# A change to a kernel

A Trainium2 kernel in raw Bass. Each change is traced through the code before it is run; then its result is given, and at the end why.

## The inputs

From the reference program:

~~~python
D_MODEL = 1024
BATCH = 1
SEQ = 256
DEPTH = 2
MEM_LEN = 256
D_FF = 2816
LN_EPS = 1e-5
RMS_EPS = 1e-6
ROPE_THETA = 10000.0
DEEPNORM_ALPHA = (2 * DEPTH) ** 0.25
DEEPNORM_BETA = (8 * DEPTH) ** -0.25
Q_BLOCK = 128
NEG_INF = -1e30
N_BRANCHES = 4
GMLP_CHUNK = 128
GMLP_GROUPS = 4
GMLP_WIDTH = 512
GMLP_GROUP_DIM = GMLP_WIDTH // GMLP_GROUPS
CONV_WIDTH = 512
CONV_K = 3
MLA_HEADS = 8
MLA_Q_RANK = 256
MLA_KV_RANK = 128
MLA_NOPE = 64
MLA_ROPE = 32
MLA_V = 64
NSA_HEADS = 8
NSA_KV_GROUPS = 2
NSA_HPG = NSA_HEADS // NSA_KV_GROUPS
NSA_DIM = 64
NSA_KV_WIDTH = NSA_KV_GROUPS * NSA_DIM
CMP_BLOCK = 32
CMP_STRIDE = 16
SLC_BLOCK = 64
SLC_TOPK = 8
WINDOW = 512
XATTN_HEADS = 4
XATTN_DIM = 128
IN_SPLITS = (GMLP_WIDTH, GMLP_WIDTH,
             CONV_WIDTH, CONV_WIDTH, CONV_WIDTH,
             MLA_Q_RANK, MLA_KV_RANK, MLA_ROPE,
             NSA_HEADS * NSA_DIM) + (NSA_KV_WIDTH,) * 6 + (NSA_HEADS * 3,) + (D_MODEL,) * N_BRANCHES
IN_WIDTH = sum(IN_SPLITS)
def setup_inputs(seed=0):
    out = dict(first_inputs(seed))
    for name, value in second_inputs(seed + 1).items():
        if name != "x":
            out[name + "_2"] = value
    return out
def setup_inputs(seed=0):
    import zlib
    import numpy as np
    out = dict(_drawn_inputs(seed))
    spreads = {}
    factors = {'b_in': 5.232,
     'gmlp_ln_g': 8.0,
     'gmlp_ln_b': 8.0,
     'gmlp_bs': 8.0,
     'mla_qnorm_g': 8.0,
     'mla_kvnorm_g': 8.0,
     'nsa_pe_k': 25.384,
     'nsa_pe_v': 8.0,
     'ple_norm_2': 14.339,
     'gla_gate_bias_2': 3.507,
     'gla_head_norm_2': 3.908,
     'lru_conv_b_2': 3.083,
     'lru_ba_2': 64.0,
     'lru_bx_2': 42.167,
     'hgrn_lb_logits_2': 8.0,
     'hgrn_head_norm_2': 2.842}
    for name, (base, spread) in spreads.items():
        noise = np.random.default_rng([zlib.crc32(name.encode()), seed]).standard_normal(out[name].shape)
        drawn = base * np.exp(spread * noise) if base else spread * noise
        out[name] = __import__('jax').numpy.asarray(drawn.astype(out[name].dtype))
    for name, factor in factors.items():
        out[name] = (out[name] * factor).astype(out[name].dtype)
    return out
~~~

## The kernel

This version passes the check below. Parts that the changes do not touch are left out, as marked.

~~~python
from contextlib import ExitStack
import numpy as np
import concourse.bass as bass
from concourse import mybir
P = 128
F32 = mybir.dt.float32
F32R = mybir.dt.float32r
BF16 = mybir.dt.bfloat16
ACT = mybir.ActivationFunctionType
ALU = mybir.AluOpType
AX = mybir.AxisListType
D = 1024
T = 256
DC = D // P
TT = T // P
FF = 2816
FC = FF // P
DEPTH = 2
ALPHA = float((2 * DEPTH) ** 0.25)
LN_EPS, RMS_EPS = 1e-5, 1e-6
N_CMP, CMP = 15, 16
NEG = -1e30
Z_QL, Z_KVL, Z_V, Z_KC, Z_VC, Z_MISC, Z_KS, Z_KW, Z_VS, Z_VW, Z_Q = 0, 2, 3, 7, 8, 9, 10, 11, 12, 13, 14
# ... lines 24 to 31 stand in the diff
         "rot_kc", "vc_rows", "rot_q0", "rot_q1", "rot_q2", "rot_q3", "place", "cs0", "cs1", "cs2", "cs3", "cmp_t",
         "mix0", "mix1", "mix2", "mix3"]
ASIDE_GLA = ["gate", "kt", "kv0", "kv1", "o0", "o1", "ss0", "ss1"]
ASIDE_HGRN = ["kt0", "kt1", "kv0a", "kv0b", "kt2", "kt3", "kv1a", "kv1b", "o0", "kv2a", "kv2b", "o1", "ss0", "kv3a", "kv3b",
              "ss1", "o2", "ss2", "o3", "ss3"]
def aside_number(stage, name):
    if stage == "gla":
        return DEPTH * len(ASIDE) + ASIDE_GLA.index(name)
    if stage == "hgrn":
        return DEPTH * len(ASIDE) + len(ASIDE_GLA) + ASIDE_HGRN.index(name)
    return stage * len(ASIDE) + ASIDE.index(name)
def z_chunk(base, c):
    return base + c + (UP_CHUNKS if c > Z_UP else 0)
def mixer0_chunks():
    return dict(lr=0, k=1, xr=3, xg=7, q=11, g=13)
def count_blocks():
    ffn = 3 * FC
    first = (2 * ffn + Z_N + 3 + Z_GATES + 4 * 4 + DC
             + 4 + 4 + 4 + 4)
    second = 2 * ffn + DC + 2
    mix0 = 17 + 4 + 1 + DC
    mix1 = 8 + 8 + 8 + 8 + DC
    return DEPTH * first + DEPTH * second + mix0 + mix1
def column_plan():
    plan, at = {}, 0
    sizes = []
    for l in range(DEPTH):
        sizes += [(f"ln{i}_{k}{l}", DC) for i in range(1, 5) for k in "gb"]
        sizes += [(f"b_in{l}", Z_N + Z_GATES), (f"gln_g{l}", 4), (f"gln_b{l}", 4), (f"conv{l}", 12),
                  (f"qn{l}", 2), (f"kvn{l}", 1), (f"pe_k{l}", 32), (f"pe_v{l}", 32)]
        sizes += [(f"ffn_g{l}_{i}", DC) for i in range(2)] + [(f"mix_g{l}", DC), (f"ple_g{l}", DC),
                                                              (f"lb{l}", DC)]
    sizes += [("final_g", DC), ("gate_up", 256), ("gate_b", 2), ("gla_hn", 1), ("lconv", 16), ("lconv_b", 4),
              ("lru_ba", 4), ("lru_bx", 4), ("lam", 4), ("hg_hn", 1)]
    for name, n in sizes:
        plan[name] = (at, n)
        at += n
    return plan, at
def table_plan():
    plan, at = {}, 0
    for name, n in [("ones", P), ("ident", P), ("perm64", P), ("place", P), ("tri", P), ("sel16", P),
                    ("vmask", 4 * P), ("cos64", T), ("sin64", T), ("tqe", T), ("tqo", T), ("reset", T),
                    ("ccos", CMP), ("csin", CMP), ("valid", 2 * CMP)]:
        plan[name] = (at, n)
        at += n
    return plan, at
def tables():
    plan, n = table_plan()
    out = np.zeros((P, n), np.float32)
    def put(name, a):
        a = np.asarray(a, np.float32).reshape(a.shape[0], -1)
        out[:a.shape[0], plan[name][0]:plan[name][0] + plan[name][1]] = a
    p = np.arange(P)
    def angles(pos, dim):
        inv = (np.float32(10000.0) ** (-(np.arange(0, dim, 2, dtype=np.float32) / dim))).astype(np.float32)
        a = (pos.astype(np.float32)[:, None] * inv[None, :]).astype(np.float32)
        c, s = np.cos(a).T, np.sin(a).T
        return np.concatenate([c, c]), np.concatenate([-s, s])
    put("ones", np.ones((P, P)))
    put("ident", np.eye(P))
    put("perm64", (p[:, None] // 64 == p[None] // 64) & ((p[:, None] + 32) % 64 == p[None] % 64))
    put("place", p[:64, None] % 32 == p[None] % 32)
    put("tri", p[:, None] <= p[None])
    put("sel16", p[:CMP, None] == p[None] % CMP)
    vm = np.zeros((P, 4, 2, 64))
    for h in range(8):
        vm[h * CMP:h * CMP + N_CMP, h % 4, h // 4] = 1
    put("vmask", vm)
    c, s = angles(np.arange(T), 64)
    put("cos64", np.concatenate([c, c]))
    put("sin64", np.concatenate([s, s]))
    c, s = angles(np.arange(T), 32)
    one = np.ones((64, T))
    put("tqe", np.concatenate([one, c, s]))
    put("tqo", np.concatenate([c, s, one]))
    put("reset", np.broadcast_to(np.arange(T) % 64 != 0, (P, T)))
    ends = np.arange(N_CMP) * 16 + 31
    c, s = angles(ends, 64)
    pad = np.zeros((64, 1))
    c, s = np.concatenate([c, pad], 1), np.concatenate([s, pad], 1)
    put("ccos", np.concatenate([c, c]))
    put("csin", np.concatenate([s, s]))
    q = p[:, None] + P * np.arange(TT)[None]
    valid = np.zeros((P, TT, CMP))
    valid[:, :, :N_CMP] = ends[None, None] <= q[:, :, None]
    put("valid", valid)
    after = (p[None] > p[:, None]) * NEG
    masks = np.zeros((P, 2 * T), np.float32)
    masks[:, 0:3 * P] = np.concatenate([after, 0 * after, after], 1)
    masks[:, 3 * P:] = np.repeat(((1 - valid) * NEG)[:, :, None], 4, 2).reshape(P, -1)
    return out, masks
class Tally:
    def __init__(self):
        self.n, self.it, self.per = {}, None, {}
    def value(self, key):
        v = self.n.get(key, 0)
        return v if self.it is None else self.it * self.per[key] + v
    def up(self, key, k=1):
        self.n[key] = self.n.get(key, 0) + k
        return self.value(key)
    def enter(self, it, per):
        self.it, self.per, self.start = it, per, dict(self.n)
    def leave(self, trips):
        for key, k in self.per.items():
            grown = self.n.get(key, 0) - self.start.get(key, 0)
            assert grown == k, (key, grown, k)
            self.n[key] = self.start.get(key, 0) + k * trips
        grown = {k for k in self.n if self.n[k] != self.start.get(k, 0)}
        assert grown <= set(self.per), grown - set(self.per)
        self.it, self.per = None, {}
def build_program(nc, stream, small, table, masks, mix_w, mix_b, wcmp, x_in, mem_in, p_in, out):
    NB = count_blocks()
    cols, n_cols = column_plan()
    tabs, n_tabs = table_plan()
    ctx = ExitStack()
    with ctx:
        def sb(name, shape, dt=F32):
            return ctx.enter_context(nc.sbuf_tensor(name, shape, dt))
        def sem(name):
            return ctx.enter_context(nc.semaphore(name))
        raw = sb("raw", [P, RAW, 1024])
        wh = sb("wh", [P, SPLIT, 1024], F32R)
        wl = sb("wl", [P, SPLIT, 1024], F32R)
        X = sb("X", [P, DC, T])
        XHB = sb("XHB", [P, DC, T + 2], F32R)
        XLB = sb("XLB", [P, DC, T + 2], F32R)
        XH, XL = XHB[:, :, 0:T], XLB[:, :, 0:T]
        W8 = sb("W8", [P, DC, T])
        M = sb("M", [P, DC, T])
        Z = sb("Z", [P, Z_N, T])
        G = sb("G", [P, 2, DC, T])
        BH = sb("BH", [P, DC, T], F32R)
        BL = sb("BL", [P, DC, T], F32R)
        O = sb("O", [P, 4, T])
        PR = sb("PR", [P, 2, 512])
        PTS = sb("PTS", [P, 2, 512])
        VSW = sb("VSW", [P, 4, P])
        SM = sb("SM", [P, n_cols])
        TB = sb("TB", [P, n_tabs])
        CAUS = sb("CAUS", [P, 3 * P], BF16)
        CMSK = sb("CMSK", [P, 2, 4 * CMP], BF16)
# ... lines 173 to 182 stand in the diff
        mx = sb("mx", [P, 2, 2])
        nm = sb("nm", [P, 2, 2])
        ls = sb("ls", [P, 2, 2])
        rl = sb("rl", [P, 2, 2])
        KC = sb("KC", [P, 2, CMP])
        VCs = sb("VCs", [CMP, P])
        VCB = sb("VCB", [P, 4, P])
        c8 = sb("c8", [P, 6, 8])
        LB = sb("LB", [P, 3, DC])
        LC = sb("LC", [P, 5, 4])
        BB = sb("BB", [P, 2, 2])
        BQ = sb("BQ", [P, 8])
        Y = ctx.enter_context(nc.psum_tensor("Y", [P, 4, 512], F32))
        R = ctx.enter_context(nc.psum_tensor("R", [P, RING, 512], F32))
        raw_landed = [sem(f"raw_landed{i}") for i in range(RAW)]
        hi_done, lo_done, block_begun = sem("hi_done"), sem("lo_done"), sem("block_begun")
        chunk_ready = sem("chunk_ready")
        bank_taken = [sem(f"bank_taken{i}") for i in range(RING)]
        small_landed, x_landed, wcmp_landed = sem("small_landed"), [sem("x_landed0"), sem("x_landed1")], sem("wcmp_landed")
        x_scaled, x_final, head_ready, head_hi, head_split, head_taken = (sem("x_scaled"), sem("x_final"), sem("head_ready"),
                                                                           sem("head_hi"), sem("head_split"), sem("head_taken"))
        piece_read = sem("piece_read")
        x_squared, sq_added, sum_ready = sem("x_squared"), sem("sq_added"), sem("sum_ready")
        lb_shifted, lb_exp, stored_ready = sem("lb_shifted"), sem("lb_exp"), sem("stored_ready")
        mix_landed, in_landed = sem("mix_landed"), sem("in_landed")
        p_split = sem("p_split")
        lam_abs, gate_abs, gate_ln, cum_ready, cum_exp, k_decayed = (sem("lam_abs"), sem("gate_abs"), sem("gate_ln"),
                                                                     sem("cum_ready"), sem("cum_exp"), sem("k_decayed"))
        lconv_done, lconv_hi, lconv_split = sem("lconv_done"), sem("lconv_hi"), sem("lconv_split")
        lam_ready, lru_a, lru_var, lru_sqrt = sem("lam_ready"), sem("lru_a"), sem("lru_var"), sem("lru_sqrt")
        gelu_arg, gelu_tanh, tanh_done = sem("gelu_arg"), sem("gelu_tanh"), sem("tanh_done")
        f_bounded, f_logged, states_done = sem("f_bounded"), sem("f_logged"), sem("states_done")
        o_squared, o_rstd = sem("o_squared"), sem("o_rstd")
        outs_scaled, outs_hi, outs_split = sem("outs_scaled"), sem("outs_hi"), sem("outs_split")
        act_step, dve_step = sem("act_step"), sem("dve_step")
        dve_act, dve_pe, act_dve, act_pe = sem("dve_act"), sem("dve_pe"), sem("act_dve"), sem("act_pe")
        scores_ready, pt_ready, o_ready, o_taken, y_ready = (sem("scores_ready"), sem("pt_ready"), sem("o_ready"),
                                                             sem("o_taken"), sem("y_ready"))
        out_stored, pool_const = sem("out_stored"), sem("pool_const")
        aside_ready, aside_taken = sem("aside_ready"), [sem(f"aside_taken{i}") for i in range(4)]
        lat_sq, lat_rstd, lat_scaled, lat_hi, lat_split = (sem("lat_sq"), sem("lat_rstd"), sem("lat_scaled"), sem("lat_hi"),
                                                           sem("lat_split"))
        v_centred, v_sq, v_rstd, v_normed = (sem("v_centred"), sem("v_sq"), sem("v_rstd"), sem("v_normed"))
        cx_built, kc_copied, vc_copied, kc_roped, q_roped = (sem("cx_built"), sem("kc_copied"), sem("vc_copied"),
                                                             sem("kc_roped"), sem("q_roped"))
        place_built, q_up, kv_up, ws_masked = sem("place_built"), sem("q_up"), sem("kv_up"), sem("ws_masked")
        cs_shifted, cs_exp, cmp_done = sem("cs_shifted"), sem("cs_exp"), sem("cmp_done")
        conv_split, us_split = sem("conv_split"), sem("us_split")
        def col(name, i=0, k=1):
            a = cols[name][0]
            return SM[:, a + i:a + i + k]
        def tab(name, rows=P):
            a, n = tabs[name]
            return TB[0:rows, a:a + n]
        ONES, IDF = tab("ones"), tab("ident")
        QM = Z[:, 0:8, :]
        VM = W8[:, 0:4, :].rearrange("p (a b) t -> p a (b t)", a=2)
        VT = W8[:, 4:8, :].rearrange("p (a b) t -> p a (b t)", a=2)
        KX = O[:, 0:2, :].rearrange("p a (l n) -> p (a l) n", n=CMP)
        VX = O[:, 2:4, :].rearrange("p a (l n) -> p (a l) n", n=CMP)
        KM = M
        BSR = PTS[0:1, 1, :]
        WC = G[:, :, :, :].rearrange("p a c t -> p a (c t)")
        HH, HL = BH, BL
        HEADS = [Y[:, b, 0:T] for b in (3, 0, 3, 1)]
        SQ, RS = Y[:, 3, T:2 * T], Y[:, 3, 0:T]
        EB = M
        HID = W8
        flat = lambda v: v.rearrange("p a t -> p (a t)")
        ROOTS_G = [(S2, S3), (flat(G[:, 0, 0:2, :]), flat(G[:, 0, 2:4, :]))]
        ROOTS_H = [(S2, S3), (flat(O[:, 0:2, :]), flat(O[:, 2:4, :]))]
        def mla_unit(h):
            return dict(q=QM[:, h, :], k=KM[:, h, :], v=lambda kt: VM[:, kt, h * 64:h * 64 + 64], row=64 * (h % 2), width=64,
                        c=h // 2, first=True, last=h % 2 == 1, opens=h % 2 == 0, gate=None, scale=96 ** -0.5, full=False)
        def nsa_unit(u):
            c, br, g = u // 4, u // 2 % 2, u % 2
            k = Z_KS if br == 0 else Z_KW
            s = slice(64 * g, 64 * g + 64)
            return dict(q=Z[s, Z_Q + c, :], k=Z[s, k, :], v=lambda kt: VSW[:, 2 * br + kt, s], row=64 * g, width=64, c=c,
                        first=False, last=u % 4 == 3, opens=u % 4 == 0, gate=3 * (4 * g + c) + 1 + br, scale=0.125, full=False)
# ... lines 263 to 268 left out
        def _(sp):
            sp.dma_start(raw[:, 0, :], stream[0]).then_inc(raw_landed[0], 16)
            for h in range(2):
                sp.dma_start(X[:, 4 * h:4 * h + 4, :], x_in[:, 4 * h:4 * h + 4, :]).then_inc(x_landed[h], 16)
            for n in range(1, RAW):
                sp.dma_start(raw[:, n, :], stream[n]).then_inc(raw_landed[n], 16)
# ... lines 275 to 277 left out
            trips = (NB - RAW) // RAW
            with sp.Fori(0, trips) as it:
                for j in range(RAW):
                    sp.wait_ge(lo_done, it * RAW + (j + 1))
                    sp.dma_start(raw[:, j, :], stream[it * RAW + (RAW + j)]).then_inc(raw_landed[j], 16)
            for n in range(RAW + trips * RAW, NB):
                sp.wait_ge(lo_done, n - RAW + 1)
                sp.dma_start(raw[:, n % RAW, :], stream[n]).then_inc(raw_landed[n % RAW], 16)
        @block.gpsimd
        def _(pool):
# ... lines 288 to 292 left out
            def low(j):
                r, s = j % RAW, j % SPLIT
                pool.tensor_tensor(wl[:, s, 0:512], raw[:, r, 0:512], wh[:, s, 0:512].bitcast(F32), ALU.subtract)
                pool.tensor_tensor(wl[:, s, 512:], raw[:, r, 512:], wh[:, s, 512:].bitcast(F32), ALU.subtract).then_inc(lo_done, 1)
            trips = NB // BODY
            with pool.Fori(0, trips) as it:
                for j in range(BODY):
                    pool.wait_ge(hi_done, it * BODY + (j + 1))
                    low(j)
            for n in range(trips * BODY, NB):
# ... lines 303 to 305 left out
        def _(pe):
            t = Tally()
            t.n.update(block=0, chunk=0)
            def claim():
                m = t.n["chunk"]
                t.up("chunk")
                b = m % RING
                if m >= RING:
                    pe.wait_ge(bank_taken[b], t.value(("round", b)))
                t.up(("round", b))
                return R[:, b, :]
            def weights():
                n = t.n["block"]
                pe.wait_ge(lo_done, t.up("block"))
                return n % SPLIT
# ... lines 321 to 386 left out
            def taken(m):
                pe.wait_ge(bank_taken[m % RING], m // RING + 1)
# ... lines 389 to 409 left out
            def ffn(kind, mean=None, lead=0):
# ... lines 411 to 444 left out
                with pe.Fori(0, trips) as it:
                    t.enter(it, {"block": BODY, "chunk": 8, dve_pe: 4, **{("round", b): 2 for b in range(RING)}})
# ... lines 447 to 566 left out
            def mixer(l):
                base = t.n["chunk"]
                def evicted(c):
                    m = z_chunk(base, c)
                    pe.wait_ge(bank_taken[m % RING], m // RING + 1)
# ... lines 572 to 604 left out
                def up():
# ... lines 606 to 620 left out
                    pe.matmul(o[:, 0:T], tab("place", 64), S1[0:64, :], start=True, stop=True).then_inc(aside_ready, 1)
# ... lines 622 to 706 left out
                for u in range(0, 16, 4):
                    units[u]["before"] = lambda c=u // 4: pe.matmul(
                        Y[:, 3, 0:T], VCB[:, c, :], S4[:, 0:T], start=True, stop=False, skip_group_check=True)
# ... lines 710 to 773 left out
            def gla():
# ... lines 775 to 777 left out
                def evicted(m):
                    pe.wait_ge(bank_taken[(base + m) % RING], (base + m) // RING + 1)
# ... lines 780 to 844 left out
            def hgrn():
                base = t.n["chunk"]
                spare = lambda name: spare_of("hgrn", name)
                def evicted(m):
                    pe.wait_ge(bank_taken[(base + m) % RING], (base + m) // RING + 1)
# ... lines 850 to 964 left out
        def _(act):
            t = Tally()
            t.n.update(hi=0, chunk=0, begun=1)
            def split_next():
# ... lines 969 to 971 left out
                act.wait_ge(raw_landed[n % RAW], t.up(("raw", n % RAW), 16))
                if n >= SPLIT:
                    act.wait_ge(block_begun, t.up("begun"))
                t.up("hi")
                act.activation(wh[:, n % SPLIT, :], raw[:, n % RAW, :], ACT.Copy).then_inc(hi_done, 1)
# ... lines 977 to 987 left out
            def chunk():
                m = t.n["chunk"]
                act.wait_ge(chunk_ready, t.up("chunk"))
                t.up(("round", m % RING))
                return m, R[:, m % RING, :]
            def skip(k):
                for _ in range(k):
                    m = t.n["chunk"]
                    t.up("chunk")
                    t.up(("round", m % RING))
            def take(i, m, wait=True):
                i.then_inc(bank_taken[m % RING], 1)
                if wait:
                    act.wait_ge(bank_taken[m % RING], t.value(("round", m % RING)))
            def ready_of(stage, name):
                n = aside_number(stage, name)
                act.wait_ge(aside_ready, n + 1)
                return Y[:, n % 4, :]
            def took_of(i, stage, name):
                i.then_inc(aside_taken[aside_number(stage, name) % 4], 1)
            def need(s, k=1):
                act.wait_ge(s, t.up(s, k))
            def roots(stage, j, buffers):
                o = ready_of(stage, f"ss{j}")
                v, y = buffers[j % 2]
                step(act.activation(v[:, 0:512], o, ACT.Ln, scale=1.0 / 128 if stage == "gla" else 1.0 / 512, bias=EPS[:, 1:2]))
                act.activation(y[:, 0:512], v[:, 0:512], ACT.Exp, scale=-0.5).then_inc(o_rstd, 1)
            def piece(c, gain):
                from_dve()
                give_dve(act.activation(XH[:, c, :], X[:, c, :], ACT.Identity, scale=gain(c)))
                if c % 2 == 1:
                    act.activation(flat(W8[:, c - 1:c + 1, :]), flat(X[:, c - 1:c + 1, :]), ACT.Square).then_inc(x_squared, 1)
            def pieces(gain, bias=None, table=True):
                if table:
                    act.preload_act_table_set("natural_log_exp_and_others")
                if bias is not None:
                    give_dve(act.activation(XHB[:, :, T:T + 2], bias.unsqueeze(2).to_broadcast([P, DC, 2]), ACT.Copy))
                for c in range(DC):
                    piece(c, gain)
            def last_splits(gain):
                for c in range(DC - 1):
                    split_next()
                    if c == 0:
                        act.preload_act_table_set("natural_log_exp_and_others")
                    for p in {1: (0,), 2: (1, 2), 3: (3,), 4: (4,), 5: (5,), 6: (6, 7)}.get(c, ()):
                        piece(p, gain)
                skip(DC)
            def late_root(eps, keep=False):
                need(sum_ready)
                step(act.activation(S2[:, 0:T], SQ, ACT.Ln, scale=1.0 / D, bias=EPS[:, eps:eps + 1]))
                give_dve(act.activation(S3[:, 0:T], S2[:, 0:T], ACT.Exp, scale=-0.5))
                if not keep:
                    act.preload_act_table_set("exp_and_others")
            def piece_again(c, src):
                act.wait_ge(piece_read, t.up(piece_read))
                give_dve(act.activation(XH[:, c, :], src, ACT.Copy))
            def last_again(src):
                act.wait_ge(chunk_ready, t.value("chunk"))
                give_dve(act.activation(XH[:, DC - 1, :], src, ACT.Copy))
            def ffn(kind, late=None, eps=None):
                def gate(j):
                    e, a = EB[:, j % 2, :], M[:, 2 + j % 2, :]
                    if kind == "first":
                        m, o = chunk()
                        a = o[:, 0:T]
                        skip(1)
                    else:
                        from_dve()
                        skip(2)
                    if kind == "ln":
                        step(act.activation(a, a, ACT.Identity, bias=BB[:, j % 2, 0:1]))
                    give_dve(act.activation(e, a, ACT.Tanh, scale=0.5))
                def rounded(j):
                    from_dve()
                    give_dve(act.activation(HH[:, j % 2, :], HID[:, j % 2, :], ACT.Copy))
                def pair(j):
                    gate(j)
                    split_next()
                    rounded(j)
                    split_next()
                    split_next()
                if kind == "ln":
                    skip(1)
                split_next()
                if kind != "first":
                    late_root(eps)
                    split_next()
                gate(0)
                if kind != "first":
                    split_next()
                rounded(0)
                if kind == "first":
# ... lines 1080 to 1086 stand in the diff
                    t.enter(it, per)
                    for j in range(4):
                        pair(j + 1)
                    t.leave((FC - 2) // 4)
                if late is not None:
                    late()
                pair(FC - 1)
            def rstd(n, scale, eps, width=T):
                m, o = chunk()
                step(act.activation(S2[:, 0:width], o[:, 0:width], ACT.Ln, scale=scale, bias=EPS[:, eps:eps + 1]))
                give_dve(act.activation(S3[:, 0:width], S2[:, 0:width], ACT.Exp, scale=-0.5))
            def norm(n, src, mean, scale, eps, bias, hi, keep=False, squared=None, made=None):
                act.preload_act_table_set("natural_log_exp_and_others")
                if mean:
                    skip(1)
                for c in range(n):
                    from_dve()
                    give_pe(act.activation(W8[:, c, :], src(c), ACT.Square))
                    if squared is not None:
                        squared(c)
                rstd(n, scale, eps)
                if not keep:
                    act.preload_act_table_set("exp_and_others")
                if hi is not None:
                    for c in range(n):
                        from_dve()
                        b = 0.0 if bias is None else bias(c)
                        give_dve(act.activation(hi[:, c, :], W8[:, c, :], ACT.Identity, bias=b))
                        if made is not None:
                            made(c)
            def softmax(u, a):
                from_dve()
                S, b = Y[:, u % 2, :], u % 2
                cuts = (0, 256, 512) if a["full"] else (0, 128, 384)
                for tt in range(TT):
                    i = act.activation(PR[:, b, cuts[tt]:cuts[tt + 1]], S[:, cuts[tt]:cuts[tt + 1]], ACT.Exp, scale=a["scale"],
                                       bias=nm[:, b, tt:tt + 1], accum_out=ls[:, b, tt:tt + 1])
                    step(i) if tt == 0 else give_dve(i)
            def turned(u, a):
                act.wait_ge(pt_ready, t.up(pt_ready))
                w = 512 if a["full"] else 384
                give_pe(act.activation(PTS[:, u % 2, 0:w], Y[:, 2, 0:w], ACT.Copy))
            def attention(units, filler):
                for u in range(len(units) + 2):
                    if u >= 2:
                        turned(u - 2, units[u - 2])
                    if u < len(units):
                        softmax(u, units[u])
                        filler(u)
            def attention_pairs(units, filler):
                for p in range(len(units) // 2 + 1):
                    for u in (2 * p - 2, 2 * p - 1):
                        if u >= 0:
                            turned(u, units[u])
                    for u in (2 * p, 2 * p + 1):
                        if u < len(units):
                            softmax(u, units[u])
                    for u in (2 * p, 2 * p + 1):
                        if u < len(units):
                            filler(u)
            def plain(dst, scale=1.0, wait=False):
                m, o = chunk()
                take(act.activation(dst, o[:, 0:T], ACT.Copy, scale=scale), m, wait)
            def mixer(l):
                def z(c):
                    split_next()
                    m, o = chunk()
                    take(act.activation(Z[:, c, :], o[:, 0:T], ACT.Identity, bias=col(f"b_in{l}", c)), m, wait=False)
                base = t.n["chunk"]
                def evicted(c):
                    m = z_chunk(base, c)
                    act.wait_ge(bank_taken[m % RING], m // RING + 1)
                ready = lambda name: ready_of(l, name)
                took = lambda i, name: took_of(i, l, name)
                def root(name, at, scale, eps, sem_):
                    o = ready(name)
                    step(act.activation(S2[:, at:at + T], o[:, 0:T], ACT.Ln, scale=scale, bias=EPS[:, eps:eps + 1]))
                    act.activation(S3[:, at:at + T], S2[:, at:at + T], ACT.Exp, scale=-0.5).then_inc(sem_, 1)
                def up():
                    for _ in range(3):
# ... lines 1167 to 1179 left out
                def aside(c):
# ... lines 1181 to 1218 left out
                    if c == 31:
                        o = ready("cmp_t")
                        took(act.activation(S4[:, 0:T], o[:, 0:T], ACT.Copy), "cmp_t")
# ... lines 1222 to 1435 left out
            def hgrn(after):
                base = t.n["chunk"]
                def evicted(m):
                    act.wait_ge(bank_taken[(base + m) % RING], (base + m) // RING + 1)
# ... lines 1440 to 1579 left out
            for l in range(DEPTH):
# ... lines 1581 to 1598 left out
                act.wait_ge(bank_taken[m % RING], t.value(("round", m % RING)))
# ... lines 1600 to 1611 left out
        def _(dve):
# ... lines 1613 to 1625 left out
            def chunk():
                m = t.n["chunk"]
                dve.wait_ge(chunk_ready, t.up("chunk"))
                t.up(("round", m % RING))
                return m, R[:, m % RING, :]
            def skip(k):
                for _ in range(k):
                    m = t.n["chunk"]
                    t.up("chunk")
                    t.up(("round", m % RING))
            def take(i, m):
                i.then_inc(bank_taken[m % RING], 1)
                dve.wait_ge(bank_taken[m % RING], t.value(("round", m % RING)))
            def taken():
                m = t.n["chunk"] - 1
                dve.wait_ge(bank_taken[m % RING], t.value(("round", m % RING)))
# ... lines 1642 to 1656 left out
            def hidden_rms(j, opens=False):
# ... lines 1658 to 1660 left out
                if opens:
                    step(stt(S4[:, 0:T], S3[:, 0:T], 0.25, S3[:, 0:T], ALU.mult, ALU.mult))
# ... lines 1663 to 1665 left out
                take(tt_(v, o[:, 0:T], S4[:, 0:T], ALU.mult), m)
                give_act(tt_(h, e, v, ALU.mult))
                split_hidden(j)
            def hidden_ln(j, opens=False):
# ... lines 1670 to 1676 left out
                if opens:
                    step(ts_(S4[:, 0:T], S3[:, 0:T], 0.25, None, ALU.mult))
# ... lines 1679 to 1681 left out
                tt_(v, o[:, 0:T], S4[:, 0:T], ALU.mult)
# ... lines 1683 to 1685 left out
            def ffn(kind, late=None, gain=None, bias=None):
# ... lines 1687 to 1699 left out
                else:
                    per = {"chunk": 8, dve_pe: 4, act_dve: 8, dve_act: 4 if kind == "first" else 8,
                           **{("round", b): 2 for b in range(RING)}}
# ... lines 1703 to 1887 left out
            def mixer(l):
                base = t.n["chunk"]
                def evicted(c):
                    m = z_chunk(base, c)
                    dve.wait_ge(bank_taken[m % RING], m // RING + 1)
# ... lines 1893 to 1904 left out
                def rope(name, c):
                    o = ready(name)
                    took(tt_(S1[:, :], o[:, 0:T], tab("sin64"), ALU.mult), name)
                    step(tt_(Z[:, c, :], Z[:, c, :], tab("cos64"), ALU.mult))
                    return tt_(Z[:, c, :], Z[:, c, :], S1[:, :], ALU.add)
# ... lines 1910 to 1976 left out
                took(tt_(S1[:, 0:CMP], o[:, 0:CMP], tab("csin"), ALU.mult), "rot_kc")
                step(tt_(KC[:, 1, :], KC[:, 0, :], tab("ccos"), ALU.mult))
                signal(tt_(KC[:, 1, :], KC[:, 1, :], S1[:, 0:CMP], ALU.add), kc_roped, l + 1)
# ... lines 1980 to 1986 left out
                signal(tt_(S1[0:64, :], Z[0:64, Z_MISC, :], tab("tqo")[0:64, :], ALU.mult), place_built, l + 1)
# ... lines 1988 to 2100 left out
            def gla(after):
                c = mixer0_chunks()
                base = t.n["chunk"]
                def evicted(m):
                    dve.wait_ge(bank_taken[(base + m) % RING], (base + m) // RING + 1)
# ... lines 2106 to 2212 left out
            def hgrn(after):
                base = t.n["chunk"]
                def evicted(m):
                    dve.wait_ge(bank_taken[(base + m) % RING], (base + m) // RING + 1)
# ... lines 2217 to 2509 left out
~~~

## The check

Each version is built for the chip and then run in the instruction-level simulator with its race detector on. The run must end, and the outputs must be finite and agree with the reference within bounds. A version can fail by a data race, a semaphore race, a deadlock, NaN or inf, wrong values, a read of memory that it has not written, or a refusal by the build. The simulator fills memory that was never written with NaN and refuses most reads of bytes that still belong to an earlier tile.

## Change 1, to the kernel above

~~~diff
--- before.py
+++ after.py
@@ -24,8 +24,8 @@
 Z_CC, Z_CH, Z_CB, Z_U, Z_N = 18, 22, 26, 30, 34
 Z_UP, UP_CHUNKS = 21, 14
 Z_GATES = 4 * DC
-RAW = 6
-SPLIT = 4
+RAW = 3
+SPLIT = 6
 BODY = 12
 RING = 4
 ASIDE = ["lat_q", "lat_kv", "v_mean", "v_var", "ck0", "ck1", "cv0", "cv1", "misc", "vsw", "rot_ks", "rot_kw", "vt0", "vt1",
@@ -173,10 +173,10 @@
         IDB = sb("IDB", [P, P], BF16)
         ZB = sb("ZB", [P, 512], BF16)
         WS = sb("WS", [P, 4, P])
-        S1 = sb("S1", [P, T])
         S2 = sb("S2", [P, 512])
         S3 = sb("S3", [P, 512])
         S4 = sb("S4", [P, 512])
+        S1 = S4[:, T:2 * T]
         EPS = sb("EPS", [P, 4])
         NB_IN = sb("NB_IN", [P, Z_GATES])
         GT = sb("GT", [P, 2, 24])
@@ -1080,7 +1080,7 @@
                     split_next()
                     split_next()
                 per = {"hi": BODY, "chunk": 8, "begun": BODY, act_dve: 8, dve_act: 4 if kind == "first" else 8,
-                       **{("round", b): 2 for b in range(RING)}, **{("raw", r): 32 for r in range(RAW)}}
+                       **{("round", b): 2 for b in range(RING)}, **{("raw", r): 16 * BODY // RAW for r in range(RAW)}}
                 if kind == "ln":
                     per[act_step] = 4
                 with act.Fori(0, (FC - 2) // 4) as it:
~~~

### Trace

1. Hunks in order.
   - Constants: `RAW` 6→3 and `SPLIT` 4→6. This touches `raw` (slots `n % RAW`), `wh`/`wl` (slots `n % SPLIT`), the list `raw_landed`, and the waits on `lo_done` and `block_begun`.
   - Buffers: the tensor `S1` goes, and the name becomes `S4[:, T:2 * T]`, columns 256 to 511.
   - ACT's `per`: the count per raw slot goes from 32 to `16 * BODY // RAW`, now 64.

2. Space. Bytes per partition:
   - `raw` 12288, `wh` and `wl` 24576 each: 61440.
   - `X` 8192, `XHB`/`XLB` 16512, `W8`/`M` 16384, `Z` 34816, `G` 16384, `BH`/`BL` 16384: running total 170112.
   - `O`, `PR`, `PTS` 12288 and `VSW` 2048: 184448.
   - `SM`: 2·257 + 300 = 814 columns, 3256. `TB`: 2624 columns, 10496. Total 198200.
   - `CAUS`, `CMSK`, `IDB`, `ZB`, `WS` 4352; `S2` to `S4` 6144: 208696.
   - `EPS` through `BQ` 3504: 212200.

   The Trainium skill's SBUF page gives about 208 KiB usable, 212992 bytes. The slack is 792. Rounding each small tensor to 32 bytes would add about 120. A separate `S1` (1024) would have exceeded the limit. It fits.

3. Raw ring. SP preloads blocks 0, 1, 2. In trip 0, j=0, it waits `lo_done` ≥ 1 and loads block 3 into slot 0; a middle trip 50, j=2, waits 153 and loads block 155 into slot 2. `count_blocks` gives 836, so trips = 277 and the loop ends at block 833. The tail takes n = 834 and 835, waiting 832 and 833, into slots 0 and 1. Can a refill overtake a reader? `lo_done` for block n−3 comes from Pool's second subtract, which follows `hi_done` from ACT's read of the slot. Both readers precede the refill.

4. Landing counts. Twelve splits per body over three slots are four per slot, 64, which agrees with the new `per`. Slot 0's first wait is 16, the next 32. The second DMA on a semaphore is issued only after ACT's wait on the first has passed, so two loads never fill one count together.

5. Weight slots. Block 6 is the first to reuse slot 0. `begun` starts at 1, so `t.up("begun")` yields 2: PE's increment of `block_begun` for block 1, by which it is past block 0. Block n waits for n−4 under the new size, again the increment for block n−6+1. The Tally starts at the same value whichever size is used. Pool writes `wl` only after `hi_done`, so it inherits that order. Twelve is a multiple of 6 and of 3, so the static indices in `low(j)` and PE's `n % SPLIT` repeat correctly through loop trips.

6. Does the loop's assertion on `"begun": BODY` hold? In the first ffn, `kind == "first"`, three splits precede the loop. The wait exists only for `n >= SPLIT`, so the twelve traced splits give twelve increments only if the loop starts at n ≥ 6, that is with at least three splits made before `ffn`. The earlier size needed only one. The call site (in lines 1440 to 1579) is left out, so the count is unsettled. `rounded(0)` after a single split also needs the second weight block, so some pre-splitting exists. If it is fewer than three, `t.leave` asserts while building. This stays open.

7. Deadlock through a smaller raw ring: ACT splitting block 3 needs slot 0 refilled, needing Pool's `low(0)`, needing `hi_done` 1. None of these needs PE. More weight slots only loosen the wait on PE. The printed cycle closes.

8. `S1` aliasing. Printed `S4` accesses are all `[:, 0:T]`: `hidden_rms`, `hidden_ln`, the `cmp_t` copy, and the `VCB` matmul. Printed `S1` accesses are `rope`, `rot_kc` with `[:, 0:CMP]`, and `place` with `[0:64, :]`. Columns 0–255 and 256–511 share no byte. `S1` is written by DVE before each printed read, and `place` has `place_built`. `cmp_t` landing while `S1` is live touches the other half.

9. Operands. `S1[0:64, :]` slices an AP, as `XH[:, c, :]` already does. The start partition stays 0, the column offset is 1024 bytes, aligned for fp32, with unit inner step. The matmul's moving operand and the DVE operands remain legal.

10. Forecast weighing. Ring arithmetic, landing counts, space and aliasing all close. The riskiest access is the reuse of `wh[:, 0, :]` by block 6, ordered by `act.wait_ge(block_begun, t.up("begun"))`. The remaining danger is the build-time assertion of step 6, which rests on lines left out; no printed line shows it failing. A pass is the likelier forecast, with a builder refusal as the alternative.

Verdict before the run: it passes the check (chance of passing: 68 in 100).

### Result

The version passed the check.

## Why change 1 passed

A near version was refused by the build:

~~~text
AssertionError: ran out of SBUF while allocating tensor VCB (dt.float32[128, 4, 128]); need 2048B, have 1984B (base=227360, top=229344)
  line 2506, in kernel: build_program(nc, *args, out)
  line 189, in build_program: VCB = sb("VCB", [P, 4, P])
  line 149, in sb: return ctx.enter_context(nc.sbuf_tensor(name, shape, dt))
~~~

From that version to this one:

~~~diff
--- before.py
+++ after.py
@@ -174,8 +174,8 @@
         ZB = sb("ZB", [P, 512], BF16)
         WS = sb("WS", [P, 4, P])
-        S1 = sb("S1", [P, T])
         S2 = sb("S2", [P, 512])
         S3 = sb("S3", [P, 512])
         S4 = sb("S4", [P, 512])
+        S1 = S4[:, T:2 * T]
         EPS = sb("EPS", [P, 4])
         NB_IN = sb("NB_IN", [P, Z_GATES])
@@ -1081,5 +1081,5 @@
                     split_next()
                 per = {"hi": BODY, "chunk": 8, "begun": BODY, act_dve: 8, dve_act: 4 if kind == "first" else 8,
-                       **{("round", b): 2 for b in range(RING)}, **{("raw", r): 32 for r in range(RAW)}}
+                       **{("round", b): 2 for b in range(RING)}, **{("raw", r): 16 * BODY // RAW for r in range(RAW)}}
                 if kind == "ln":
                     per[act_step] = 4
~~~

Space is where it most easily breaks. `raw` goes from six slots to three while `wh` and `wl` go from four to six, so the rings grow from 14 to 15 rows of 4096 bytes. `S1 = S4[:, T:2 * T]` then gives back the 1024 bytes of `S1 = sb("S1", [P, T])`.

The near version kept that allocation and stopped at `VCB`: 2048 bytes needed, 1984 left, 64 short. Without it, 3008 would be left there. `VCB` and the five tensors after it take 2496, counting each in 32-byte units as the trace assumes, so 512 remain. The rule is the build's limit in the message; the SBUF page's roughly 208 KiB is consistent with it.

The alias is safe in the printed lines because every printed `S4` access is `[:, 0:T]`, columns 0 to 255, while `S1` holds 256 to 511.

The other edit, `16 * BODY // RAW`, is needed too: twelve splits over three slots raise each raw count by 64. A fixed 32 would trip `assert grown == k` in `leave`. The near version has that 32 but stopped at the allocation first, so that assertion is not run.

Slot reuse stays ordered by `act.wait_ge(block_begun, t.up("begun"))` and SP's waits on `lo_done`.

On a chip. No chip run of this version is shown, and a pass in the simulator leaves that open.

The trace in hindsight. Step 2 decided it, and the near version's message confirms its claim that a separate `S1` overflows. Its total of 212200 recounts; its 792 of slack less 120 of rounding gives 672, while the message implies about 512.

Step 5 holds. In "Block n waits for n−4" the n−4 is the count of `block_begun`, not a block index: block 6 waits for a count of 2, which is the increment for block 1, the "n−6+1" of the same sentence.

Step 6 rested on left-out lines. The build passing `leave` settles that at least three splits come before the first `ffn`. Step 8 covered printed accesses only; the pass shows no race or wrong value from the left-out ones in the simulator.

To carry over. When ring sizes change in a kernel near the SBUF limit, add up every allocation in bytes, check that an aliased scratch uses columns no live access of its host touches, and recompute each per-loop semaphore count that depends on the ring size.
